# A change to a kernel

A Trainium2 kernel in raw Bass. Each change is traced through the code before it is run; then its result is given, and at the end why.

## The inputs

From the reference program:

~~~python
D_MODEL = 1024
BATCH = 1
SEQ = 1024
DEPTH = 2
DEC_BATCH = 8
DEC_SEQ = 16
PAST_LEN = 1024
CHUNK = 64
Q_BLOCK = 128
N_EVEN = (DEPTH + 1) // 2
N_ODD = DEPTH // 2
DN_ALPHA = (2.0 * DEPTH) ** 0.25
DN_BETA = (8.0 * DEPTH) ** -0.25
LN_EPS = 1e-5
NORM_EPS = 1e-6
ROPE_THETA = 500000.0
MLA_HEADS = 8
MLA_Q_LORA = 256
MLA_KV_LORA = 256
MLA_NOPE = 64
MLA_ROPE = 32
MLA_V = 64
MLA_SCALE = (MLA_NOPE + MLA_ROPE) ** -0.5
RET_HEADS = 8
RET_DK = 64
RET_DV = 64
RET_THETA = 10000.0
GLA_HEADS = 4
GLA_DK = 64
GLA_DV = 128
GLA_LOW_RANK = 16
GLA_GATE_NORM = 16.0
SWA_HEADS = 8
SWA_KV_HEADS = 2
SWA_GROUP = SWA_HEADS // SWA_KV_HEADS
SWA_HD = 64
WINDOW = 128
WINDOW_CHUNKS = WINDOW // CHUNK
SWA_ROT = SWA_HD // 4
SWA_SCALE = SWA_HD ** -0.5
D_FF = 2816
CONV_W = 3
EVEN_SIZES = (MLA_Q_LORA, MLA_KV_LORA, MLA_ROPE, RET_HEADS * RET_DK, RET_HEADS * RET_DK, RET_HEADS * RET_DV, RET_HEADS * RET_DV)
IN_EVEN = sum(EVEN_SIZES)
IN_ODD = sum(ODD_SIZES)
~~~

The reference program's inputs, by name, type and shape:

~~~text
x_prompt: float32 [1, 1024, 1024]
x_sample: float32 [8, 16, 1024]
cache_mla_ckv: float32 [1, 8, 1024, 256]
cache_mla_kpe: float32 [1, 8, 1024, 32]
state_ret: float32 [1, 8, 8, 64, 64]
state_gla: float32 [1, 8, 4, 64, 128]
cache_swa_k: float32 [1, 8, 128, 2, 64]
cache_swa_v: float32 [1, 8, 128, 2, 64]
state_ffn_conv: float32 [2, 8, 2, 5632]
w_in_even: float32 [1, 1024, 2592]
mla_q_norm: float32 [1, 256]
mla_w_uq: float32 [1, 256, 768]
mla_kv_norm: float32 [1, 256]
mla_w_ukv: float32 [1, 256, 1024]
ret_norm: float32 [1, 512]
w_out_even: float32 [1, 1024, 1024]
w_in_odd: float32 [1, 1024, 2320]
gla_w_a2: float32 [1, 16, 256]
gla_b_a: float32 [1, 256]
gla_norm: float32 [1, 512]
swa_sinks: float32 [1, 8]
w_out_odd: float32 [1, 1024, 1024]
ffn_w_up: float32 [2, 1024, 5632]
ffn_conv_w: float32 [2, 3, 5632]
ffn_conv_b: float32 [2, 5632]
ffn_w_down: float32 [2, 2816, 1024]
ln_mix_g: float32 [2, 1024]
ln_mix_b: float32 [2, 1024]
ln_ffn_g: float32 [2, 1024]
ln_ffn_b: float32 [2, 1024]
~~~

## The kernel

This version passes the check below. Parts that the changes do not touch are left out, as marked.

~~~python
from contextlib import contextmanager
import numpy as np
import concourse.bass as bass
from concourse import mybir
F = mybir.dt.float32
R = mybir.dt.float32r
ACT = mybir.ActivationFunctionType
ALU = mybir.AluOpType
AX = mybir.AxisListType
P = 128
D = 1024
KD = D // P
SEQ = 1024
TP = SEQ // P
NT = TP + 1
TOK = NT * P
NB = 8
# ... lines 18 to 27 left out
NJ = FF // P
# ... lines 29 to 89 left out
    def wait(self, pe, k, i=0):
# ... lines 91 to 103 left out
def phase_latents(c, M):
# ... lines 105 to 119 left out
    HALVES = (slice(0, 6), slice(6, NT))
# ... lines 121 to 288 left out
def phase_mla_prompt(c, M):
# ... lines 290 to 310 left out
    PLAN = [(-1, 0) + p for p in EARLY + tuple(("v", 0, t) for t in range(3))] + [(p[0], 0) + p[1:] for p in FIRST]
# ... lines 312 to 333 left out
    with nc.Block() as block:
# ... lines 335 to 365 left out
        def _(pe):
            def piece(j):
# ... lines 368 to 370 left out
                elif kind == "v":
# ... lines 372 to 377 left out
                for s in range(2):
                    if kind == "q":
                        last = nc.tensor.matmul(PS[:, bank(j), 0:GRP], wq[:, x, s, :], M.latT[:, s, g * GRP:(g + 1) * GRP], start=s == 0, stop=s == 1)
                    elif kind == "k":
                        last = nc.tensor.matmul(PS[:, bank(j), :], wk[:, s, :, :].rearrange("p x n -> p (x n)"), M.latT[:, 2 + s, g * 512:(g + 1) * 512],
                                                start=s == 0, stop=s == 1)
                    elif kind == "v":
# ... lines 385 to 441 left out
        def _(act):
            def piece(j):
# ... lines 444 to 447 left out
                elif kind == "k":
# ... lines 449 to 451 left out
                elif kind == "v":
# ... lines 453 to 533 left out
def phase_mla_sample(c, M, W):
# ... lines 535 to 579 left out
    with nc.Block() as block:
# ... lines 581 to 670 left out
        def _(act):
# ... lines 672 to 685 left out
            def step(b, s, now, last1, last2):
# ... lines 687 to 689 left out
                more = now and (not isinstance(b, int) or b + 1 < NB)
                if more:
# ... lines 692 to 714 left out
        def _(dve):
# ... lines 716 to 731 left out
            def step(b, s, now, last1, last2):
                more = now and (not isinstance(b, int) or b + 1 < NB)
                if more:
# ... lines 735 to 737 left out
                if now:
# ... lines 739 to 742 left out
                    if more:
# ... lines 744 to 787 left out
def phase_linear(c, block, ret, X, G):
# ... lines 789 to 818 left out
    S = c.sb(tag + "_state", [DK, 3, P])
# ... lines 820 to 826 left out
    names = ("consts", "chunk_used", "qk_ready", "vg_ready", "transposed", "qkT_ready", "scored", "pT_ready", "kv_done", "state_ready",
             "pv_done", "o_ready", "stats", "rstd", "turn_done", "vm_ready", "s0_loaded", "stored", "s1_ready", "dve", "act", "zeroed", "s0_used", "sc_ready", "s1_stored")
# ... lines 829 to 836 left out
    if True:
# ... lines 838 to 1039 left out
        def _(dve):
# ... lines 1041 to 1107 left out
            def centre(i, tiles):
                dve.wait_ge(orr, 9 * i + tiles[-1] + 1)
                if i + 1 < TURNS:
                    dve.wait_ge(pv, 9 * i + 9)
                    dve.sem_inc(s0u, 1)
                o = outputs_of(i, tiles).rearrange("p t (h d) -> p t h d", h=HH)
                if ret:
                    link(nc.vector.tensor_reduce(out=heads(tiles), in_=o, axis=AX.X, op=ALU.add))
                    link(nc.vector.tensor_scalar(heads(tiles), heads(tiles), -1.0 / dv, None, ALU.mult))
                    link(nc.vector.tensor_tensor(o, o, stats_of(tiles), ALU.add))
# ... lines 1118 to 1131 left out
            def norm_late(part):
                if part == 0:
                    centre(TURNS - 1, LATE)
# ... lines 1135 to 1143 left out
            for s in range(TILES + 2):
# ... lines 1145 to 1154 left out
                if s >= NT + 3:
                    i, p = (s - 3) // NT - 1, (s - 3) % NT
                    if p == 0:
                        centre(i, range(NT))
# ... lines 1159 to 1162 left out
                if s == TILES - 1:
                    centre(TURNS - 1, EARLY)
# ... lines 1165 to 1169 left out
def phase_swa(c, G):
# ... lines 1171 to 1200 left out
    ORDER = (TP,) + tuple(range(TP))
# ... lines 1202 to 1219 left out
    with nc.Block() as block:
# ... lines 1221 to 1279 left out
        def _(pe):
# ... lines 1281 to 1417 left out
            for s in range(SLOTS):
# ... lines 1419 to 1423 left out
                elif s < TILES:
# ... lines 1425 to 1656 left out
class Norm:
    def __init__(self, c, tag, gain, bias):
# ... lines 1659 to 1664 left out
        names = ("eps", "stats", "std", "rstd", "normed", "scaled", "x_ready")
# ... lines 1666 to 1668 left out
    def stats(self, dve, link, t):
        x, nc = self.c.XM[:, t, :], self.nc
        for q in range(2):
            last = nc.vector.bn_stats(self.sts[:, q, :], x[:, q * 512:(q + 1) * 512])
        link(last)
        link(nc.vector.bn_aggr(self.mv[:, t % 2, :], self.sts[:].rearrange("p a b -> p (a b)")))
        dve.sem_inc(self.var, 1)
# ... lines 1676 to 1684 left out
    def rstd(self, dve, link, t):
        nc, mv = self.nc, self.mv
        dve.wait_ge(self.std, t + 1)
        link(nc.vector.reciprocal(mv[:, t % 2, 1:2], mv[:, t % 2, 1:2]))
        link(nc.vector.tensor_scalar(self.nb[:, t % 2:t % 2 + 1], mv[:, t % 2, 0:1], mv[:, t % 2, 1:2], -1.0, ALU.mult, ALU.mult))
        dve.sem_inc(self.rs, 1)
    def centre(self, dve, link, t):
        x = self.c.XM[:, t, :]
        link(self.nc.vector.scalar_tensor_tensor(x, x, self.mv[:, t % 2, 0:1], self.gain, ALU.subtract, ALU.mult))
    def finish(self, dve, link, t, done):
        mv, x = self.mv[:, t % 2, 1:2], self.c.XM[:, t, :]
        dve.wait_ge(self.std, t + 1)
        link(self.nc.vector.reciprocal(mv, mv))
        self.nc.vector.scalar_tensor_tensor(x, x, mv, self.bias, ALU.mult, ALU.add).then_inc(done, 1)
    def normalise(self, act, t):
        act.wait_ge(self.rs, t + 1)
        x = self.c.XM[:, t, :]
        self.nc.scalar.activation(x, x, ACT.Identity, bias=self.nb[:, t % 2:t % 2 + 1], scale=self.mv[:, t % 2, 1:2]).then_inc(self.nd, 1)
    def scale(self, pool, t):
        pool.wait_ge(self.nd, t + 1)
        x = self.c.XM[:, t, :]
        self.nc.gpsimd.tensor_tensor(x, x, self.gain, ALU.mult).then_inc(self.gd, 1)
    def add_bias(self, eng, ops, t, done=None):
        eng.wait_ge(self.gd, t + 1)
        x = self.c.XM[:, t, :]
        ops.tensor_tensor(x, x, self.bias, ALU.add).then_inc(done or self.xr, 1)
def phase_trunk(c, block, layer, m, L):
    nc, A, PS = c.nc, c.A, c.PS
    tag = f"tk{layer}_"
    more = layer == 0
    AS_IS = 4 if layer == 0 else 0
    xTh, xTl, XM = c.xTh, c.xTl, c.XM
    if nc.sbuf_base < m.base + m.size:
        c.sb(tag + "fence", [P, (m.base + m.size - nc.sbuf_base + 3) // 4])
    xin = m.at(tag + "xin", 0, [P, 2, D])
    mgb = m.at(tag + "mix_gb", 8192, [P, 2, D])
    cv = m.at(tag + "c", 0, [P, 2, UW])
    gf = m.at(tag + "g", 9376, [P, TOK])
    whi = m.at(tag + "whi", 16384, [P, 2, KD, P], R)
    wlo = m.at(tag + "wlo", 24576, [P, 2, KD, P], R)
    u = m.at(tag + "u", 32768, [P, 2, UW])
    old = m.at(tag + "old", 42144, [P, 2, NJ * 16])
    new = m.at(tag + "new", 44960, [P, 2, NJ * 18])
    gh = m.at(tag + "gh", 48128, [P, 2, TOK], R)
    dhi = m.at(tag + "dhi", 57344, [P, 2, D], R)
    gl = m.at(tag + "gl", 65536, [P, 2, TOK], R)
    dlo = m.at(tag + "dlo", 74752, [P, 2, D], R)
    wraw = m.at(tag + "wraw", 83200, [P, 2, D])
    draw = m.at(tag + "draw", 91392, [P, D])
    cw = m.at(tag + "cw", 95488, [P, 2, NJ * 4])
    gz = [[m.at(f"{tag}g{part}_last{g}", at, [P, GRP], R) for g, at in enumerate(places)]
          for part, places in (("h", (83200, 84736, 20480)), ("l", (86272, 87808, 22016)))]
    dhz = m.at(tag + "dhi_last", 16384, [P, D], R)
    dlz = m.at(tag + "dlo_last", 24576, [P, D], R)
    fg = m.at(tag + "ffn_gain", 28672, [P, D])
    fb = m.at(tag + "ffn_bias", 32768, [P, D])
    mnorm = Norm(c, tag + "m_", mgb[:, 0, :], mgb[:, 1, :])
    fnorm = Norm(c, tag + "f_", fg[:], fb[:])
    resid = A["x_in"] if layer == 0 else A["x1"]
    dst = A["x1"] if layer == 0 else A["o_y"]
    flat = lambda a, b: PS[:, a:b, :].rearrange("p b n -> p (b n)")
    names = ("gb_loaded", "x_used", "mix_transposed", "mixT_hi", "mixT_ready", "last_half", "projected",
             "x_transposed", "xT_hi", "xT_ready", "resid_ready", "dve")
    (gl_, xu, mt, mh, ml, lh, om, xt, xh, xlo, xs, dch) = (c.sem(tag + s) for s in names)
    asis = c.sem(tag + "mix_as_is")
    xl = [c.sem(f"{tag}x_loaded{s}") for s in range(2)]
    mws = (m.mwp, m.mwv)
    names = ("consts", "a_loaded", "b_loaded", "d_loaded", "up_hi", "up_split", "d_hi", "d_split", "up_done", "u_ready", "c0_ready", "conv_done",
             "halo_ready", "state_kept", "silu_done", "g_ready", "g_hi", "g_split", "down_done", "added", "stored", "fdve", "conv_link",
             "fgb_loaded", "fx_transposed", "fxT_hi", "fxT_ready", "y_stored", "odd_normed")
    (cl, la, lb, ld, uh, us, dh, dsp, um, ur, c0, cvd, hl, sk, si, gr, ghd, gs, dm, ad, outs, fch, cch,
     fgl, fxt, fxh, fxlo, ys, fodd) = (c.sem(tag + s) for s in names)
    lab = (la, lb)
    LAST = NJ - 1
    ORDER0 = ((0, 0), (0, 1), (1, 0), (1, 1), (0, 2), (1, 2))
    HALVES = 2 * NT
    ADDED = HALVES * (NJ - 3)
    down_bank = lambda n: 3 + n % 5
    tail_pair = lambda t: t % 3
    f_banks = lambda t: 0 if t in (4, 6, 8) else 6
    F_BEHIND = 4
    CONVS = 2 * NJ + 4
    GROUPS = ((0, GRP, GRP), (GRP, 2 * GRP, GRP), (2 * GRP, SEQ, UW - 2 - 2 * GRP))
    WHOLE = (NT - 2, NT - 1)
    by_dve = lambda t: t in WHOLE or not more and t % 2 == 1
    def normed(t):
        return (fodd if by_dve(t) else fnorm.xr), len([x for x in range(t + 1) if by_dve(x) == by_dve(t)])
    def ge(eng, sem, v):
        if not isinstance(v, int) or v > 0:
            eng.wait_ge(sem, v)
    def pick(ap, j):
        return ap[j] if isinstance(j, int) else one(ap, j)
    def cols(j, a, n):
        return slice(j * a, j * a + n) if isinstance(j, int) else bass.ds(j * a, n)
    def col4(j, n):
        return slice(4 * j + n, 4 * j + n + 1) if isinstance(j, int) else bass.ds(4 * j + n, 1)
    def pairs(eng, step):
        with eng.Fori(0, (NJ - 2) // 2) as r:
            step(2 * r + 1, 1)
            step(2 * r + 2, 0)
    def tile(t):
        return slice(t * P, (t + 1) * P)
    def by_k(ap):
        return ap.rearrange("p (k n) -> p k n", n=P)
    if True:
        @block.sync
        def _(sp):
            for k in range(4, KD):
                m.load(sp, k)
            sp.wait_ge(L.td, L.norms)
            sp.wait_ge(L.outs, 64 * (2 if layer == 0 else 1))
            sp.wait_ge(L.out1, 64 * (2 if layer == 0 else 1))
            for ab in range(2):
                sp.dma_start(wraw[:, ab, :], A["w_up"][layer, 0, ab]).then_inc(lab[ab], 16)
            sp.dma_start(draw[:], A["w_down"][layer, 0]).then_inc(ld, 16)
            sp.dma_start(cw[:], A["conv_w"][layer]).then_inc(cl, 16)
            for t in range(NT):
                if t < 2:
                    sp.wait_ge(mws[t], 3)
                else:
                    sp.wait_ge(xu, t - 1)
                sp.dma_start(xin[:, t % 2, :], resid[t]).then_inc(xl[t % 2], 16)
                if t == 1:
                    for half, n in enumerate(("ln_mix_g", "ln_mix_b")):
                        sp.wait_ge(mws[half], 4)
                        sp.dma_start(mgb[:, half, :], A[n][layer].partition_broadcast(P)).then_inc(gl_, 16)
            sp.wait_ge(om, NT)
            sp.dma_start(old[:], A["conv_old"][layer]).then_inc(cl, 16)
            def step(j, par):
                for ab in range(2):
                    sp.wait_ge(us, 2 * j + ab - 1)
                    sp.dma_start(wraw[:, ab, :], pick(A["w_up"][layer, :, ab], j)).then_inc(lab[ab], 16)
                sp.wait_ge(dsp, j)
                sp.dma_start(draw[:], pick(A["w_down"][layer], j)).then_inc(ld, 16)
            pairs(sp, step)
            step(LAST, 1)
            sp.wait_ge(um, 6 * NJ)
            sp.dma_start(fg[:], A["ln_ffn_g"][layer].partition_broadcast(P)).then_inc(fgl, 16)
            sp.wait_ge(cvd, CONVS)
            sp.wait_ge(sk, 2 * NJ)
            sp.dma_start(fb[:], A["ln_ffn_b"][layer].partition_broadcast(P)).then_inc(fgl, 16)
            sp.dma_start(A["o_conv"][layer], new[:]).then_inc(outs, 16)
            for t in range(NT):
                sp.wait_ge(*normed(t))
                sp.dma_start(dst[t], XM[:, t, :]).then_inc(ys, 16)
            sp.wait_ge(outs, 16)
            sp.wait_ge(ys, 16 * NT)
        @block.gpsimd
        def _(pool):
            for k in range(0, KD, 2):
                m.make_lo(pool, nc.gpsimd, k, m.mwp)
            for started in (ad, dm):
                pool.sem_inc(started, 1)
            def split_up(j, ab):
                pool.wait_ge(uh, 2 * j + ab + 1)
                nc.gpsimd.tensor_tensor(wlo[:, ab].rearrange("p k n -> p (k n)"), wraw[:, ab, :],
                                        whi[:, ab].rearrange("p k n -> p (k n)").bitcast(F), ALU.subtract).then_inc(us, 1)
            def halos(j):
                for ab in range(2):
                    ge(pool, cvd, 2 * j + ab - 1)
                    halo = u[:, ab, US:].rearrange("p (b t) -> p b t", b=NB)[:, :, 0:2]
                    nc.gpsimd.tensor_copy(halo, old[:, ab, cols(j, 16, 16)].rearrange("p (b t) -> p b t", b=NB)).then_inc(hl, 1)
            def split_down(j, par):
                pool.wait_ge(dh, j + 1)
                lo, hi = (dlz[:], dhz[:]) if par is None else (dlo[:, par, :], dhi[:, par, :])
                if par is None:
                    pool.wait_ge(um, 6 * LAST + 5)
# ... lines 1852 to 1896 left out
            for t in range(NT - len(WHOLE)):
                fnorm.scale(pool, t)
                if not by_dve(t):
                    fnorm.add_bias(pool, nc.gpsimd, t)
        @block.tensor
        def _(pe):
# ... lines 1903 to 1940 left out
            def down(j, par):
                pe.wait_ge(gs, j + 1)
                pe.wait_ge(dsp, j + 1)
                for n in range(HALVES):
                    ge(pe, ad, HALVES * j + max(n - 4, 0) + 1)
                    half_down(PS[:, down_bank(n), :], (gh[:, par], gl[:, par]), (dhi[:, par], dlo[:, par]), n // 2, n % 2, True, True).then_inc(dm, 1)
            def f_t(t):
                pe.wait_ge(*normed(t))
                if t == 4:
                    pe.wait_ge(ad, 1 + ADDED + 7)
                elif t:
# ... lines 1952 to 1959 left out
            def tail_two(t):
                pe.wait_ge(ad, 1 + ADDED + max(t - 2, 0))
# ... lines 1962 to 2029 left out
            for t in range(NT):
# ... lines 2031 to 2033 left out
                if more and t >= F_BEHIND:
                    f_t(t - F_BEHIND)
            if more:
                for t in range(NT - F_BEHIND, NT):
                    f_t(t)
        @block.scalar
        def _(act):
# ... lines 2041 to 2163 left out
            fnorm.early_root(act)
# ... lines 2165 to 2167 left out
            for t in range(NT):
                if more and t >= F_BEHIND:
                    f_hi(t - F_BEHIND)
                fnorm.root(act, t)
                if t not in WHOLE:
                    fnorm.normalise(act, t)
            if more:
                for t in range(NT - F_BEHIND, NT):
                    f_hi(t)
        @block.vector
        def _(dve):
            link = Chain(dve, dch)
            mnorm.set_eps(dve)
            fnorm.set_eps(dve)
            def mix_lo(t):
                if t:
                    dve.wait_ge(mh, t + 1)
                elif AS_IS:
# ... lines 2186 to 2199 left out
            m.make_lo(dve, nc.vector, 5, m.mwv)
            m.make_lo(dve, nc.vector, 7, m.mwv)
            for t in range(NT):
                if t + 1 < NT:
                    mix_lo(t + 1)
                if t >= 3:
                    x_lo(t - 3)
                if t >= 1:
                    mnorm.add_bias(dve, nc.vector, t - 1)
                dve.wait_ge(om, t + 1)
                dve.wait_ge(xl[t % 2], 16 * (t // 2 + 1))
                link(nc.vector.scalar_tensor_tensor(XM[:, t, :], xin[:, t % 2, :], ALPHA, flat(2 + 2 * (t % 2), 4 + 2 * (t % 2)), ALU.mult, ALU.add))
                dve.sem_inc(xu, 1)
                mnorm.stats(dve, link, t)
                mnorm.rstd(dve, link, t)
            x_lo(NT - 3)
            x_lo(NT - 2)
            mnorm.add_bias(dve, nc.vector, NT - 1)
            x_lo(NT - 1)
            def conv(j, ab):
                dve.wait_ge(c0, 2 * j + ab + 1)
                nc.vector.scalar_tensor_tensor(cv[:, ab, 2:], u[:, ab, 1:UW - 1], cw[:, ab, col4(j, 1)], cv[:, ab, 2:], ALU.mult, ALU.add).then_inc(cch, 1)
                dve.wait_ge(cch, 2 * j + ab + 1)
                nc.vector.scalar_tensor_tensor(cv[:, ab, 2:], u[:, ab, 0:UW - 2], cw[:, ab, col4(j, 0)], cv[:, ab, 2:], ALU.mult, ALU.add).then_inc(cvd, 1)
            def conv_group(g):
                a, _, n = GROUPS[g]
                for ab in range(2):
                    i = 2 * LAST + 2 * g + ab
                    out = cv[:, ab, 2 + a:2 + a + n]
                    dve.wait_ge(c0, i + 1)
                    nc.vector.scalar_tensor_tensor(out, u[:, ab, 1 + a:1 + a + n], cw[:, ab, col4(LAST, 1)], out, ALU.mult, ALU.add).then_inc(cch, 1)
                    dve.wait_ge(cch, i + 1)
                    nc.vector.scalar_tensor_tensor(out, u[:, ab, a:a + n], cw[:, ab, col4(LAST, 0)], out, ALU.mult, ALU.add).then_inc(cvd, 1)
            def gate_group(g):
                a, b, _ = GROUPS[g]
                dve.wait_ge(si, LAST + g + 1)
                dve.wait_ge(cvd, 2 * LAST + 2 * g + 2)
                if g == 0:
                    dve.wait_ge(gs, LAST)
                last = nc.vector.tensor_tensor(gf[:, a:b], cv[:, 0, 2 + a:2 + b], cv[:, 1, 2 + a:2 + b], ALU.mult)
                if g == 2:
                    new_a, new_b = (cv[:, ab, US:].rearrange("p (b t) -> p b t", b=NB)[:, :, 2:] for ab in range(2))
                    last = nc.vector.tensor_tensor(gf[:, SEQ:].rearrange("p (b t) -> p b t", b=NB), new_a, new_b, ALU.mult)
                last.then_inc(gr, 1)
            def gate(j):
                dve.wait_ge(si, j + 1)
                dve.wait_ge(cvd, 2 * j + 2)
                ge(dve, gs, j)
                nc.vector.tensor_tensor(gf[:, 0:SEQ], cv[:, 0, 2:US], cv[:, 1, 2:US], ALU.mult)
                new_a, new_b = (cv[:, ab, US:].rearrange("p (b t) -> p b t", b=NB)[:, :, 2:] for ab in range(2))
                nc.vector.tensor_tensor(gf[:, SEQ:].rearrange("p (b t) -> p b t", b=NB), new_a, new_b, ALU.mult).then_inc(gr, 1)
            def add(j, n):
                dve.wait_ge(dm, HALVES * j + n + 2)
                x = XM[:, n // 2, n % 2 * 512:n % 2 * 512 + 512]
                nc.vector.tensor_tensor(x, x, PS[:, down_bank(n), :], ALU.add).then_inc(ad, 1)
            def tail_add(t):
                dve.wait_ge(dm, 1 + ADDED + t + 1)
                b = 2 * tail_pair(t)
                nc.vector.tensor_tensor(XM[:, t, :], XM[:, t, :], flat(b, b + 2), ALU.add).then_inc(ad, 1)
            def step(j):
                conv(j, 0)
                for n in range(HALVES):
                    add(j - 1, n)
                conv(j, 1)
                gate(j)
            conv(0, 0)
            conv(0, 1)
            gate(0)
            dve.wait_ge(xs, NT)
            with dve.Fori(0, (NJ - 4) // 2) as r:
                step(2 * r + 1)
                step(2 * r + 2)
            step(LAST - 2)
            conv(LAST - 1, 0)
            conv(LAST - 1, 1)
            gate(LAST - 1)
            for g in range(3):
                conv_group(g)
                gate_group(g)
            def f_lo(t):
# ... lines 2280 to 2303 stand in the diff
def build(nc, A, mask_columns, stages=99):
    c = Ctx(nc, A)
    c.at = mask_columns
    c.xTh = c.sb("xT_hi", [P, KD, TOK], R)
    c.xTl = c.sb("xT_lo", [P, KD, TOK], R)
    c.XM = c.sb("x_or_mix", [P, NT, D])
    c.ident = c.sb("ident", [P, P])
    c.PS = nc.alloc_psum_tensor("psum", [P, 8, 512], F)
    c.masks = c.sb("masks", list(A["masks"].shape))
    def run(phase, *args):
        with nc.cleanup_on_exit():
            phase(c, *args)
    aligned = lambda: (nc.sbuf_base + 31) // 32 * 32
    W = Bag()
    W.w = Split(c, "retw", KD, 512, lambda i, k: A["w_ret"][i, k], base=aligned())
    W.prj, W.raw = c.sem("ret_projected"), 6
    with nc.cleanup_on_exit():
        M = Bag()
        M.latT = c.sb("latT", [P, 4, TOK])
        M.KT = c.sb("mla_kT", [P, TOK + 512])
        M.T = c.sb("mla_tab", [P, TOK])
        M.ckv_s = c.sb("ckv_new", [P, 256])
        M.wq = c.sb("mla_wq", [P, 2, 2, P])
        M.wk = c.sb("mla_wk", [P, 2, 2, NOPE])
        M.wl = c.sem("mla_w_loaded")
        M.kl = [c.sem(f"cacheT_loaded{b}") for b in range(2)]
        run(phase_latents, M)
        M.qabs = c.sb("q_abs", [P, 2, MLA_H, P])
        M.qpe = c.sb("q_pe", [P, MLA_H, P])
        M.wuv = c.sb("w_uv", [P, 2, 512])
        M.cache_end = c.sb("cacheT_end", [P, 512])
        if stages > 1:
            run(phase_mla_prompt, M)
        if stages > 2:
            run(phase_mla_sample, M, W)
    with nc.cleanup_on_exit():
        c.sb("ret_pad", [P, max(aligned() - nc.sbuf_base, 4) // 4])
        X = MixWeights(c, 0, aligned())
        with nc.Block() as block:
            phase_trunk(c, block, 0, X, phase_linear(c, block, True, X, W))
    with nc.cleanup_on_exit():
        G = Bag()
        G.dec = c.sb("gla_dec", [64, 96])
        G.decs = c.sb("gla_decs", [64, 32])
        c.sb("gla_pad", [P, max(aligned() - nc.sbuf_base, 4) // 4])
        base = aligned()
        G.eB = c.sb("gla_eB", [P, NT, 256])
        G.eN = c.sb("gla_eN", [P, NT, 256])
        G.w = Split(c, "glaw", KD, 384, lambda i, k: A["w_gla"][i, k], base=aligned())
        G.prj = c.sem("gla_projected")
        run(phase_swa, G)
        X = MixWeights(c, 1, base)
        with nc.Block() as block:
            phase_trunk(c, block, 1, X, phase_linear(c, block, False, X, G))
def rope_angles(pos, dim, theta):
    inv = (np.float32(1.0) / (np.float32(theta) ** (np.arange(0, dim, 2, dtype=np.float32) / np.float32(dim)))).astype(np.float32)
    ang = pos.astype(np.float32)[:, None] * inv[None, :]
    return np.cos(ang).astype(np.float32), np.sin(ang).astype(np.float32)
def constants():
    tok = np.arange(P)
    pos = np.concatenate([np.arange(SEQ), np.tile(PAST + np.arange(ST), NB)])
    stream = tok // ST
    out = {"ident": np.eye(P, dtype=np.float32)}
    m = {}
    tri = (tok[:, None] <= tok[None, :]).astype(np.float32)
    m["TRI"] = tri
    m["TRIS"] = tri * (stream[:, None] == stream[None, :])
    m["MID"] = tri - (tok[:, None] < 64).astype(np.float32)
    m["OWN8"] = (stream[:, None] == np.arange(NB)[None, :]).astype(np.float32)
    m["SEL"] = np.stack([tok < 64, tok >= 64, tok >= 0], 1).astype(np.float32)
    m["OWN"] = NEG * (stream[None, :] != np.arange(NB)[:, None]).reshape(1, NB * P)
    groups = {"masks": ("TRI", "TRIS", "MID", "OWN8", "SEL"), "mla_own": ("OWN",)}
    cols = {}
    for group, members in groups.items():
        rows = max(m[n].shape[0] for n in members)
        parts, at = [], 0
        for n in members:
            full = np.zeros((rows, m[n].shape[1]), np.float32)
            full[:m[n].shape[0]] = m[n]
            cols[n] = at
# ... lines 2384 to 2516 left out
~~~

## The check

Each version is built for the chip and then run in the instruction-level simulator with its race detector on. The run must end, and the outputs must be finite and agree with the reference within bounds. A version can fail by a data race, a semaphore race, a deadlock, NaN or inf, wrong values, a read of memory that it has not written, or a refusal by the build. The simulator fills memory that was never written with NaN and refuses most reads of bytes that still belong to an earlier tile. The race detector takes semaphore waits and drains, with what follows from them, as order. Queue order serves between TensorE's matmuls and transposes, except in the row-tile case below; on another engine it does not order a compute instruction's write after an earlier compute instruction's read, whatever the distance. It also counts as data races, when nothing orders them, two engines on one PSUM bank and 32-partition quadrant, reads included; two matmuls from different row tiles of one tiling mode into one bank and quadrant; and two Pool instructions in which different Q7 cores both read or both write the same 16 partitions, the cores being counted from each operand's start partition. A wait on an engine's compute instruction covers its earlier compute instructions. Most reads of SBUF or PSUM bytes last written under another tensor's name are refused, padding included.

## Change 1, to the kernel above

~~~diff
--- before.py
+++ after.py
@@ -2280,24 +2280,40 @@
                 dve.wait_ge(fxh, t + 1)
                 nc.vector.tensor_tensor(xTl[:, :, tile(t)], by_k(flat(f_banks(t), f_banks(t) + 2)), xTh[:, :, tile(t)].bitcast(F), ALU.subtract).then_inc(fxlo, 1)
             flink = Chain(dve, fch)
-            for t in range(NT):
+            def add_and_stats(t):
                 tail_add(t)
                 dve.wait_ge(ad, 1 + ADDED + t + 1)
                 fnorm.stats(dve, flink, t)
+            for t in range(NT - 1):
+                add_and_stats(t)
                 if t >= 2 and by_dve(t - 2) and t - 2 not in WHOLE:
                     fnorm.add_bias(dve, nc.vector, t - 2, fodd)
+                if t - 1 in WHOLE:
+                    fnorm.finish(dve, flink, t - 1, fodd)
                 if t in WHOLE:
                     if t == WHOLE[0]:
                         dve.wait_ge(fgl, 32)
                     fnorm.centre(dve, flink, t)
-                if more and t >= F_BEHIND:
-                    f_lo(t - F_BEHIND)
-                if t in WHOLE:
-                    fnorm.finish(dve, flink, t, fodd)
                 else:
+                    if more and t >= F_BEHIND:
+                        f_lo(t - F_BEHIND)
                     fnorm.rstd(dve, flink, t)
+            tail_add(NT - 1)
             if more:
-                for t in range(NT - F_BEHIND, NT):
+                f_lo(NT - 2 - F_BEHIND)
+            dve.wait_ge(ad, 1 + ADDED + NT)
+            fnorm.stats(dve, flink, NT - 1)
+            if more:
+                f_lo(NT - 1 - F_BEHIND)
+            elif NT - 3 not in WHOLE and by_dve(NT - 3):
+                fnorm.add_bias(dve, nc.vector, NT - 3, fodd)
+            fnorm.finish(dve, flink, NT - 2, fodd)
+            fnorm.centre(dve, flink, NT - 1)
+            if more:
+                f_lo(NT - F_BEHIND)
+            fnorm.finish(dve, flink, NT - 1, fodd)
+            if more:
+                for t in range(NT - F_BEHIND + 1, NT):
                     f_lo(t)
 class Bag:
     pass
~~~

### Trace

1. The diff has one hunk region, in the vector queue of `phase_trunk`, after `f_lo`. Its pieces are:
   - `add_and_stats(t)` wraps `tail_add`, the `ad` wait and `fnorm.stats`, with the same PSUM pairs and `mv` slots.
   - The loop shrinks to `range(NT - 1)`, so t = 0..7.
   - `if t - 1 in WHOLE: fnorm.finish(...)` is added.
   - `f_lo(t - F_BEHIND)` now runs only in the `else` branch, and `finish` leaves the t in WHOLE branch.
   - A tail for tile 8 is unrolled: `tail_add(8)`, `f_lo(3)` if `more`, the `ad` wait, `stats(8)`, `f_lo(4)` if `more` or else a conditional `add_bias(6)`, `finish(7)`, `centre(8)`, `f_lo(5)` if `more`, `finish(8)`.
   - The closing loop starts at 6 rather than 5.

2. Constants: TP = 8 and NT = 9, so WHOLE = (7, 8) and F_BEHIND = 4. `more` is True in layer 0 and False in layer 1. In layer 0 `by_dve` holds for 7 and 8. In layer 1 it holds for 1, 3, 5, 7 and 8.

3. Is every `f_lo` issued once and in order in layer 0? Trips 4, 5 and 6 give `f_lo(0)`, `f_lo(1)` and `f_lo(2)`. Trip 7 gives none. The tail gives 3, 4 and 5, and the last loop `range(6, 9)` gives 6, 7 and 8. That is nine, ascending, so the counts `fxlo` reaches keep their meaning.

4. Is every tile finished once? `t - 1 in WHOLE` for t up to 7 asks about tiles up to 6, so it never fires. Tiles 0 to 6 take `rstd`, and `finish(7)` and `finish(8)` come in the tail. For `fodd` in layer 1, `add_bias` runs for tile 1 at t = 3, tile 3 at t = 5 and tile 5 at t = 7, then `finish(7)` and `finish(8)` follow. `normed(7)` expects 4 and `normed(8)` expects 5, which agrees. `NT - 3` is tile 6, and `by_dve(6)` is False in layer 1, so the `elif` does nothing there, and Pool's `if not by_dve(t): fnorm.add_bias(...)` serves tile 6.

5. Can layer 0 deadlock?
   - `tail_add(8)` waits for `dm` from `tail_end(8)`, which PE issues after `tail_two(8)`. `tail_two(8)` waits for `ad` >= 1 + ADDED + 6, which `tail_add(5)` gives. On PE, `f_t(3)` precedes it and `f_t(4)` follows, so `f_lo(3)` is not needed first by the printed order; the waits of `f_t` in lines 1952 to 1959 are left out.
   - `f_lo(5)` needs `f_hi(5)`, which the scalar queue issues after `root(8)`. `root(8)` needs `stats(8)`, already issued.
   - `f_t(7)` needs `fodd` >= 1 from `finish(7)`, and `f_lo(7)` is later still.
   - `f_t(4)` needs `ad` >= 1 + ADDED + 7, from `tail_add(6)`.

   No cycle shows in the printed lines.

6. PSUM: `tail_add(8)` reads pair 8 % 3 = 2, banks 4 and 5. The `f_lo` reads use banks 6 and 7, or 0 and 1. `tail_add(8)` moved ahead of `f_lo(3)` shares no bank with it, and both sit on the same engine.

7. Now the `mv` slots. `stats(t)` ends with `bn_aggr(self.mv[:, t % 2, :], ...)`. `stats(8)` writes slot 0, last used by tile 6. `finish(7)`, now later than `stats(8)`, uses slot 1 and is safe from it. `sts` is one buffer, but each `bn_aggr` is linked before the next `bn_stats`.

8. Who else reads slot 0 for tile 6? `normalise(6)` on the scalar queue has `scale=self.mv[:, t % 2, 1:2]`, which is slot 0. What orders this read before the write of `bn_aggr` in `stats(8)`? The general pattern: the scalar queue issues `root(t)` then `normalise(t)`, so a wait for `std` >= t + 2, given by `root(t + 1)`, covers `normalise(t)`. Before the change, `finish(7)` ran `dve.wait_ge(self.std, t + 1)` with value 8 ahead of `stats(8)`. That wait covers `root(7)` and the earlier `normalise(6)`. It has now moved behind `stats(8)`.

9. Does another wait take its place in layer 0? `f_lo(3)` stands before `stats(8)` and holds `dve.wait_ge(fxh, t + 1)` with value 4. `f_hi(3)` is issued in the scalar loop at t = 7, after `normalise(6)` of trip 6. As the check counts a wait on an engine's instruction for its earlier ones, `normalise(6)` is covered, provided `f_hi` increments `fxh` itself; its body is left out. Layer 0 holds on that reading.

10. In layer 1 `more` is False, so `f_lo(3)` is skipped. The vector queue's waits up to `stats(8)` are:
   - `rstd(6)`: `std` >= 7, which is `root(6)`, issued before `normalise(6)`.
   - Trip 7: `dm` and `ad` for tile 7, then `add_bias(5)` with `gd` >= 6. Pool's `scale(5)` follows `nd` >= 6, so this covers `normalise(5)` only.
   - `fgl` >= 32: gain and bias loads, issued by the sync queue before its loop over `normed(t)`.
   - `tail_add(8)`: `dm`. `tail_two(8)` follows `ad` from tile 5, an increment of the vector queue itself.
   - `ad` >= 1 + ADDED + 9: again the vector queue's own increment.

   None of these reaches `normalise(6)` or anything after it. `f_t` is not issued with `more` False, so PE does not take `normed` there. Parts of `tail_two` and lines 2031 to 2033 are left out, but the printed `tail_two` wait is on `ad`, and no printed line ties it to the normalisation.

11. Could the distance save it? After `rstd(6)` increments `rs`, the scalar engine may run `normalise(6)` over 1024 columns while the vector engine proceeds with tile 7's add and stats. Time alone is no order. The Trainium skill's overview page says engines run in parallel with their own instruction streams and synchronise only through semaphores. So the scalar read of `mv[:, 0, 1:2]` and the vector write by `bn_aggr` of the same bytes are unordered, a write after read between two engines.

12. The remaining slot users: `stats(7)` overwrites slot 1 of tile 5, covered by `rstd(6)`, whose `std` >= 7 means `root(6)`, after `normalise(5)`. `nb` is written only in `rstd`, and tiles 7 and 8 do not call it. `centre(8)` reads column 0 of slot 0, linked after `bn_aggr(8)`. `finish(8)` waits for `std` >= 9. These are sound. No new operand, name or memory appears, so build legality is unchanged.

13. Weighing: layer 0 seems guarded through `f_lo(3)`, while layer 1 lost the `std` >= 8 wait and gained nothing in its place. The missing edge exists on every schedule. Values would probably still come out right by timing, but the race detector goes by order. No deadlock or count error was found to precede it. The forecast is a data race on `mv` slot 0 between `normalise(6)` and `stats(8)` in layer 1.

Verdict before the run: it fails with a data race (chance of passing: 9 in 100).

### Result

The version failed with a data race.

~~~text
RaceCondition: Single-core race (core 0)
WRITE(tk1_f_mv) without proper synchronization with prior op READ(tk1_f_mv) which is Activation instruction #1934, but this WRITE is only synchronized with Activation instructions through #1933.
Prior Instruction I-19023 : ACT Activation wait:S[tk1_f_rstd]>=7 out=[dt.float32@x_or_mix_set+6144:[[9216, 128], [1, 1024]]] in=[dt.float32@x_or_mix_set+6144:[[9216, 128], [1, 1024]], dt.float32@tk1_f_negmean_set:[[2, 128], [1, 1]], dt.float32@tk1_f_mv_set+1:[[4, 128], [1, 1]], 0] func=ActivationFunctionType.Identity  update:S[tk1_f_normed]++1
Current Instruction I-19747 : DVE BNStatsAggregate wait:S[tk1_fdve]>=32 out=[dt.float32@tk1_f_mv_set:[[4, 128], [1, 2]]] in=[dt.float32@tk1_f_sts_set:[[12, 128], [1, 12]]]  update:S[tk1_fdve]++1
~~~

## Trying a fix

Steps 8 and 10 found it: I-19023 is `normalise(6)` (`tk1_f_rstd`>=7), reading slot 0 of `tk1_f_mv`; I-19747 is `bn_aggr` in `stats(8)`. Order stops at Activation #1933, one short of #1934. Layer 1 needs `std` >= 8 before `stats(8)`.

~~~diff
--- before.py
+++ after.py
@@ -2302,4 +2302,6 @@
             if more:
                 f_lo(NT - 2 - F_BEHIND)
+            else:
+                dve.wait_ge(fnorm.std, NT - 1)
             dve.wait_ge(ad, 1 + ADDED + NT)
             fnorm.stats(dve, flink, NT - 1)
~~~

In layer 1 `std` >= 8 comes from `root(7)`, which follows `normalise(6)` on the scalar queue, so the read of slot 0 precedes `stats(8)`. `stats(7)` is already issued, so no cycle appears, and no count or space changes. Layer 0 keeps its order through `f_lo(3)`, and the message names only layer 1. A later fault hidden by this race is the remaining risk, and a small one. Chance of passing: 93 in 100.

The patched version passed the check.

The pass confirms that the patch closes the race, and no later fault showed; the patched version was not run on a chip. It cures the fault and keeps the reordering. It gives up starting layer 1's `stats(8)` before `root(7)` has finished. A wait for `fnorm.nd` >= 7, which names `normalise(6)` itself, would ask less, so `std` >= 8 is enough but not the least that layer 1 needs. That `root(7)` raises `std` to 8 rests on the left-out body of `root`, and that `f_lo(3)` orders layer 0 rests on the left-out body of `f_hi`.

## Why change 1 failed

The rule is the check's: only waits and drains, with what follows from them, order two engines. The passing kernel met it because `finish(7)` waited for `std` >= 8 ahead of `stats(8)`. The Trainium skill's overview page calls unsynced access to the same memory a real hazard, so on a chip tile 6 of layer 1 can come out wrong if the scalar engine falls behind; that was not run.

The trace in hindsight. The forecast was right. Steps 8 and 10 decided it and hold: step 8 named the moved wait, and step 10 found no substitute for it in layer 1.

Step 9 rested on the left-out body of `f_hi`, and step 5 partly on lines left out of `f_t` and the PE loop. Step 10 likewise had parts of `tail_two` unseen; the failing run settles that no hidden edge covers the read. The patched version passed with layer 0 untouched, which bears out step 9's view that layer 0 is guarded.

To carry over. When a call that contains a semaphore wait moves behind an access to a buffer that another engine also uses, list what else that wait covered on the other engines, separately for each setting of a flag such as `more` that skips a substitute wait.
